# A change to a kernel

A Trainium2 kernel in raw Bass. Each change is traced through the code before it is run; then its result is given, and at the end why.

## The inputs

From the reference program:

~~~python
D_MODEL = 1024
BATCH = 1
SEQ = 512
DEPTH = 2
GROUP_WIDTH = D_MODEL // 4
N_GROUP_HEADS = 4
HEAD_DIM = GROUP_WIDTH // N_GROUP_HEADS
SC_KERNEL = 3
CF_KERNEL = 31
FFN_KERNEL = 3
MOBA_BLOCK = 256
MOBA_TOPK = 3
QUERY_BLOCK = 128
ROPE_THETA = 500000.0
ROPE_DIM = HEAD_DIM // 4
MLA_Q_RANK = 3 * GROUP_WIDTH // 2
MLA_KV_RANK = GROUP_WIDTH // 2
MLA_NOPE_DIM = HEAD_DIM
MLA_ROPE_DIM = HEAD_DIM // 2
MLA_V_DIM = HEAD_DIM
D_FF = ((8 * D_MODEL // 3 + 127) // 128) * 128
EPS = 1e-6
NEG = -1e30
SC_COLS = 3 * GROUP_WIDTH
CF_COLS = 2 * GROUP_WIDTH
MOBA_COLS = 3 * GROUP_WIDTH
MLA_COLS = MLA_Q_RANK + MLA_KV_RANK + MLA_ROPE_DIM
IN_COLS = SC_COLS + CF_COLS + MOBA_COLS + MLA_COLS
SPLITS = (SC_COLS, SC_COLS + CF_COLS, SC_COLS + CF_COLS + MOBA_COLS)
MIX_WIDTH = 4 * GROUP_WIDTH
kernel_name = "hybrid_parallel_conv_moba_mla_block"
_drawn_inputs = setup_inputs
def setup_inputs(seed: int = 0) -> dict:
    key = jax.random.key(seed)
    ks = jax.random.split(key, 20)
    f32 = jnp.float32
    def nrm(k, shape, scale):
        return jax.random.normal(k, shape, f32) * scale
    def gain(k, shape):
        return 1.0 + 0.02 * jax.random.normal(k, shape, f32)
    L = DEPTH
    return {
        "x": jax.random.normal(ks[0], (BATCH, SEQ, D_MODEL), f32),
        "norm_mix_pre": gain(ks[1], (L, D_MODEL)),
        "norm_mix_post": gain(ks[2], (L, D_MODEL)),
        "norm_ffn_pre": gain(ks[3], (L, D_MODEL)),
        "norm_ffn_post": gain(ks[4], (L, D_MODEL)),
        "w_in": nrm(ks[5], (L, D_MODEL, IN_COLS), D_MODEL ** -0.5),
        "conv_a": nrm(ks[6], (L, SC_KERNEL, GROUP_WIDTH), SC_KERNEL ** -0.5),
        "conv_b": nrm(ks[7], (L, CF_KERNEL, GROUP_WIDTH), CF_KERNEL ** -0.5),
        "conv_b_bias": nrm(ks[8], (L, GROUP_WIDTH), 0.01),
        "ln_b_gain": gain(ks[9], (L, GROUP_WIDTH)),
        "ln_b_bias": nrm(ks[10], (L, GROUP_WIDTH), 0.01),
        "mla_q_norm": gain(ks[11], (L, MLA_Q_RANK)),
        "mla_kv_norm": gain(ks[12], (L, MLA_KV_RANK)),
        "w_uq": nrm(ks[13], (L, MLA_Q_RANK, N_GROUP_HEADS * (MLA_NOPE_DIM + MLA_ROPE_DIM)), MLA_Q_RANK ** -0.5),
        "w_ukv": nrm(ks[14], (L, MLA_KV_RANK, N_GROUP_HEADS * (MLA_NOPE_DIM + MLA_V_DIM)), MLA_KV_RANK ** -0.5),
        "w_out": nrm(ks[15], (L, MIX_WIDTH, D_MODEL), MIX_WIDTH ** -0.5),
        "w_ffn_up": nrm(ks[16], (L, D_MODEL, 2 * D_FF), D_MODEL ** -0.5),
        "conv_ffn": nrm(ks[17], (L, FFN_KERNEL, 2 * D_FF), FFN_KERNEL ** -0.5),
        "w_ffn_down": nrm(ks[18], (L, D_FF, D_MODEL), D_FF ** -0.5),
    }
def setup_inputs(seed=0):
    import zlib
    import numpy as np
    out = dict(_drawn_inputs(seed))
    spreads = {}
    factors = {'norm_ffn_post': 3.274,
     'conv_b_bias': 4.33,
     'ln_b_gain': 10.462,
     'ln_b_bias': 35.045,
     'mla_q_norm': 8.0,
     'mla_kv_norm': 8.0}
    for name, (base, spread) in spreads.items():
        noise = np.random.default_rng([zlib.crc32(name.encode()), seed]).standard_normal(out[name].shape)
        drawn = base * np.exp(spread * noise) if base else spread * noise
        out[name] = __import__('jax').numpy.asarray(drawn.astype(out[name].dtype))
    for name, factor in factors.items():
        out[name] = (out[name] * factor).astype(out[name].dtype)
    return out
~~~

## The kernel

This version passes the check below. Parts that the changes do not touch are left out, as marked.

~~~python
import concourse.bass as bass
from concourse import mybir
from contextlib import ExitStack
P = 128
T = 512
TC = T // P
D = 1024
KD = D // P
DEPTH = 2
GW = 256
HEADS = 4
DH = 64
MLA_ROPE = 32
MLA_QK = DH + MLA_ROPE
Q_RANK, KV_RANK = 384, 128
D_FF = 2816
NF = D_FF // P
# ... lines 18 to 21 left out
CF_TAPS, SC_TAPS, FFN_TAPS = 31, 3, 3
# ... lines 23 to 28 left out
SMALL = []
# ... lines 30 to 35 left out
NSMALL = _at
# ... lines 37 to 39 left out
HALFROWS = NTAPROWS // 2
# ... lines 41 to 50 left out
U_OUT = 24
U_UP = U_OUT + KD
U_DOWN = U_UP + 2 * NF
DOWN_PARTS = ((0, 8), (8, 8), (16, 6))
NU = U_DOWN + 3 * KD
RAW, SPLIT = 2, 4
LEAD = 3
G_CF, G_QK, G_V, G_CKV, G_KR, G_CQ, G_SC = 0, 4, 8, 10, 11, 12, 15
G_MQ, G_MK, G_MV, G_PV = 21, 25, 29, 31
G_OUT = 39
G_UP = G_OUT + KD
G_DOWN = G_UP + 2 * NF
NG = G_DOWN + KD
STAT, SCORE0, PT_BANKS = 4, 5, (3, 7)
RING = (0, 1, 2, 3, 5, 6, 7)
def bank_of(g):
    if g < G_PV:
        return RING[g % len(RING)]
    if g < G_OUT:
        return (g - G_PV) % 3
    return (g - (G_OUT if g < G_UP else G_UP if g < G_DOWN else G_DOWN)) % 4
def bank_up(j, first):
    return (5, 6, 7, 3)[j] if first else j
def bank_before(g):
    return max((p + 1 for p in range(g) if bank_of(p) == bank_of(g)), default=0)
EVENTS = ["pre_mix", "ckv", "cq", "ln", "post_mix", "pre_ffn", "post_ffn"]
SQUARES = dict(pre_mix=KD, ln=2, ckv=1, cq=3, post_mix=KD, pre_ffn=KD, post_ffn=KD)
# ... lines 78 to 86 left out
N_EVAC = G_OUT + 2 * NF
N_YEVAC = 2 * KD
N_XH = 2 * KD
CF_VECTOR = {3: 2, 8: 4, 9: 4, 10: 4, 11: 1, 12: 4, 13: 4, 14: 4, 15: 4}
# ... lines 91 to 100 stand in the diff
    ALU = mybir.AluOpType
    ACT = mybir.ActivationFunctionType
    def fp(ap):
        return ap.bitcast(f32)
    with ExitStack() as ctx:
        sem_names = {}
        def sem(name):
            sem_names[name] = ctx.enter_context(nc.semaphore(name))
            return sem_names[name]
        base = -(-nc.sbuf_base // 32) * 32
        at = [base]
        def place(name, shape, dt, offset=None):
            size = 4
            for n in shape[1:]:
                size *= n
            if offset is None:
                offset = at[0]
                at[0] += -(-size // 32) * 32
            return nc.alloc_sbuf_tensor_at(name, shape, dt, offset=offset)
        x = place("x", [P, KD, T], f32)
        xn_at = at[0]
        xn = place("xn", [P, KD, 2, T], f32r)
        slots_at = at[0]
        hid = place("hid", [P, NF, 2, T], f32r)
# ... lines 125 to 127 left out
        ident = place("ident", [P, P], f32)
        ones = place("ones", [P, P], f32)
        causal = place("causal", [P, T], f32)
        rope = place("rope", [P, 2, T], f32)
# ... lines 132 to 134 left out
        gain_next = place("gain_next", [P, KD], f32)
# ... lines 136 to 143 left out
        tmp_at = at[0]
        cf_out = place("cf_out", [P, 2, T], f32, tmp_at)
# ... lines 146 to 152 stand in the diff
        c_g = place("c_g", [P, T], f32, tmp_at + 4160)
        c_v = place("c_v", [P, T], f32, tmp_at + 6208)
        th = place("th", [P, T], f32, tmp_at + 8256)
        assert tmp_at + 10336 + 4096 <= nc.sbuf_usable_end, (tmp_at + 14432, nc.sbuf_usable_end)
        Y_SLOT = dict(a=0, b=2, c=4, d=6)
        QM, KM, VM, VL, CQN, CKVN, PT = 8, 10, 12, 14, 16, 19, 16
        def slot(n):
# ... lines 160 to 170 stand in the diff
        rows = place("rows", [P, DEPTH, 3, P], f32, slot(4))
        out_tok = place("out_tok", [P, TC, D], f32, slot(0))
        y = place("y", [P, KD, 2, T], f32, xn_at)
        ml_q = [xn[:, h, :, :] for h in range(HEADS)]
        ml_k = [xn[:, HEADS + h, :, :] for h in range(HEADS)]
        ps = ctx.enter_context(nc.psum_tensor("ps", [P, 8, T], f32))
        x_in = [sem(f"x_in{c}") for c in range(TC)]
        rows_in = sem("rows_in")
        ident_set = sem("ident_set")
        rope_in = sem("rope_in")
        raw_in = [sem(f"raw_in{s}") for s in range(RAW)]
        hi_done = sem("hi_done")
        lo_done = sem("lo_done")
        down_part = sem("down_part")
        xt_done = sem("xt_done")
        vt_done = sem("vt_done")
        vec_all_set = sem("vec_all_set")
        vec_set = sem("vec_set")
        gain_set = sem("gain_set")
        x_done = sem("x_done")
        xh_done = sem("xh_done")
        xl_done = sem("xl_done")
        group_done = sem("group_done")
        evac = sem("evac")
# ... lines 195 to 207 left out
        cf_sum = sem("cf_sum")
        cf_conv = sem("cf_conv")
# ... lines 210 to 221 stand in the diff
        lat_done = sem("lat_done")
        lat_norm = sem("lat_norm")
# ... lines 224 to 227 left out
        kr_lo = sem("kr_lo")
        kr_spread = sem("kr_spread")
# ... lines 230 to 235 left out
        pt_done = sem("pt_done")
        pt_hi = sem("pt_hi")
        pt_ready = sem("pt_ready")
# ... lines 239 to 303 left out
        def split_hi(act, u, l, i=0, per=0, first=False):
            n = unit_elements(u % NU)
            act.wait_ge(raw_in[u % RAW], l * (NU // RAW * 16) + i * (per // RAW * 16) + 16 * (u // RAW + 1))
            if not first and u >= SPLIT:
                s, count, step = released(u - SPLIT)
                act.wait_ge(s, l * step + i * (per if s is group_done else 2 * per // 3) + count)
            act.activation(wsp[:, u % SPLIT, 0, 0:n], raw[:, u % RAW, 0:n], ACT.Copy).then_inc(hi_done, 1)
        def split_lo(dve, u, l, i=0, per=0):
            n = unit_elements(u % NU)
            dve.wait_ge(hi_done, l * NU + i * per + u + 1)
            dve.tensor_tensor(wsp[:, u % SPLIT, 1, 0:n], raw[:, u % RAW, 0:n], fp(wsp[:, u % SPLIT, 0, 0:n]),
                              ALU.subtract).then_inc(lo_done, 1)
        def col(name, c=0):
            a = VC[name] + c
            return vec[:, a:a + 1]
# ... lines 319 to 362 left out
        def _(pe):
            def product(dst, a, b, start, stop):
                pe.matmul(dst, a[0], b[0], start=start, stop=False, skip_group_check=True)
                pe.matmul(dst, a[0], b[1], start=False, stop=False, skip_group_check=True)
                return pe.matmul(dst, a[1], b[0], start=False, stop=stop, skip_group_check=True)
# ... lines 368 to 381 left out
            def bank_free(l, count):
                pe.wait_ge(evac, l * N_EVAC + count)
# ... lines 384 to 411 left out
            def together(units, groups, l, ready):
                for u in units:
                    weights_ready(u, l)
                for k in range(KD):
                    ready(k)
                    for u, g in zip(units, groups):
                        w = weights(u)
                        bank = bank_of(g) if g < G_UP else bank_up(g - G_UP, True)
                        last = product(ps[:, bank, :], (w[:, 0, k, :], w[:, 1, k, :]), x_pairs[k],
                                       k == 0, k == KD - 1)
# ... lines 422 to 427 stand in the diff
                for c in range(TC):
                    if k == 0:
# ... lines 430 to 440 stand in the diff
                dense(3, 3, bank_of(3), x_pairs, l, between=lambda: stat("pre_mix", l))
                spread("pre_mix", l)
                for g in range(4, G_MQ):
                    if g in (G_V, G_V + 1):
                        weights_ready(U_VAL + 1, l)
                        bank_free(l, bank_before(g))
                        for h in range(2):
                            c = 2 * (g - G_V) + h
                            for k in range(KD):
                                w = weights(U_VAL + k // 4)
                                xk = [xn[:, k, s, c * P:(c + 1) * P] for s in range(2)]
                                last = product(ps[:, bank_of(g), h * GW:(h + 1) * GW], xk,
                                               (w[:, 0, k % 4, :], w[:, 1, k % 4, :]), k == 0, k == KD - 1)
                        last.then_inc(group_done, 1)
                    else:
                        weights_ready(g, l)
# ... lines 457 to 465 stand in the diff
                    if g == 17:
                        spread("cq", l)
# ... lines 468 to 521 left out
                def transposes(t):
                    c = t % TC
                    pe.wait_ge(prob_done, l * N_ATT + t + 1)
                    if t >= 2:
                        pe.wait_ge(pt_ready, l * N_ATT + t - 1)
                    for kc in range(c + 1):
# ... lines 528 to 551 stand in the diff
                    weights_ready(U_OUT + m, l)
                    if m >= 4:
# ... lines 554 to 598 left out
        def _(pool):
# ... lines 600 to 608 left out
            def sums(ev, l):
                for k in range(1, SQUARES[ev] - (ev in POST)):
                    pool.wait_ge(sq_done, l * NSQ + squares_before(ev) + k + 1)
                    if k > 1:
                        pool.wait_ge(add_done, l * NADD + adds_before(ev) + k - 1)
                    pool.tensor_tensor(sq[:, 0, :], sq[:, 0, :], sq[:, 1, :], ALU.add).then_inc(add_done, 1)
            def rsqrt(ev, l):
                pool.wait_ge(var_done, l * NEV + EVENTS.index(ev) + 1)
                pool.tensor_tensor(rstd[:, :], var[:, :], power[:, :], ALU.pow).then_inc(rstd_done, 1)
            pool.wait_ge(ident_set, 6)
            sums("pre_mix", 0)
            with pool.Fori(0, DEPTH) as l:
                rsqrt("pre_mix", l)
                for j in range(1, CF_TAPS):
                    pool.wait_ge(cf_prod, l * CF_TAPS + j + 1)
                    if j > 1:
# ... lines 625 to 631 stand in the diff
        @block.vector
        def _(dve):
            class Steps:
                n, base = 0, 0
                def mark(self, ins):
                    ins.then_inc(v_step, 1)
                    self.n += 1
                def wait(self):
                    dve.wait_ge(v_step, self.base + self.n)
            st = Steps()
            def own(s, count):
                dve.wait_ge(s, count)
            def normed_lo(gain, k, n, l):
# ... lines 645 to 662 stand in the diff
                   .then_inc(var_done, 1)
            def scale_ready(ev, l):
# ... lines 665 to 667 left out
                    dve.wait_ge(scale_done, l * 2 + 2)
                else:
# ... lines 670 to 677 stand in the diff
                dve.tensor_copy(vec[:, :], vec_all[:, l, :]).then_inc(vec_set, 1)
                dve.memset(cf_u[:, :, 0:CF_TAPS - 1], 0.0)
# ... lines 680 to 689 stand in the diff
                def scaled(dst, g, rows_=slice(0, P)):
                    dve.tensor_tensor(dst, ps[rows_, bank_of(g), :], scale_main[rows_, :], ALU.mult)\
                       .then_inc(evac, 1)
                    own(evac, ev_count(g))
                def rotate(e, shuf, half, rows_, g):
                    mask = [(j + half) % (2 * half) if j < 2 * half else j for j in range(32)]
                    src = ps[rows_, bank_of(g), :]
                    dve.tensor_tensor(e, src, rope[rows_, 0, :], ALU.mult)
                    dve.stream_shuffle(shuf, src, mask).then_inc(evac, 1)
                    own(evac, ev_count(g))
                    st.mark(dve.tensor_tensor(shuf, shuf, rope[rows_, 1, :], ALU.mult))
                    st.wait()
# ... lines 702 to 711 stand in the diff
                    dst = hid[:, Y_SLOT["a"] + c]
# ... lines 713 to 719 stand in the diff
                    if G_V < g <= G_V + 2:
                        for j in range(2):
                            c = 2 * (g - 1 - G_V) + j
                            dve.wait_ge(val_hi, l * 6 + 2 * (g - 1 - G_V) + 2)
                            ins = dve.scalar_tensor_tensor(vm[:, 1, c, :],
# ... lines 725 to 727 left out
                            if j:
                                ins.then_inc(evac, 1)
                    if g == G_KR + 2:
# ... lines 731 to 742 stand in the diff
                                                 ALU.mult, ALU.subtract).then_inc(lat_ready, 1)
# ... lines 744 to 765 left out
                    elif g in (1, 3):
# ... lines 767 to 772 left out
                        ins = dve.scalar_tensor_tensor(u, rot[:, c, :], 1.0, u, ALU.add, ALU.mult)
# ... lines 774 to 828 left out
                    for _ in range(CF_VECTOR.get(g, 0)):
# ... lines 830 to 834 left out
                        else:
                            ins = dve.scalar_tensor_tensor(cf_out[:, 0, :], cf_u[:, 0, j:j + T],
# ... lines 837 to 842 left out
                for h in range(HEADS):
                    g, n = G_MQ + h, 4 + h
# ... lines 845 to 891 stand in the diff
                    if t < N_ATT:
                        c = t % TC
                        n = (c + 1) * P
                        dve.wait_ge(ident_set, 6)
                        dve.wait_ge(score_done, l * N_ATT + t + 1)
# ... lines 897 to 903 stand in the diff
                                                 op0=ALU.add, op1=ALU.max, accum_out=rowmax[:, t:t + 1])\
# ... lines 905 to 909 left out
                    if 1 <= t <= N_ATT:
# ... lines 911 to 915 left out
                        dve.tensor_scalar(prob[:, s % NPROB, 0:n], prob[:, s % NPROB, 0:n], rowinv[:, s:s + 1], None,
                                          ALU.mult).then_inc(prob_done, 1)
                    if TRAIL <= t < N_ATT + TRAIL:
                        s = t - TRAIL
# ... lines 920 to 932 stand in the diff
                                          ALU.subtract).then_inc(evac, 1)
                def updates(ev, n0, normed):
                    last = SQUARES[ev] - 1
# ... lines 936 to 941 left out
                    for k in range(KD + 1):
# ... lines 943 to 946 left out
                        if k < KD:
# ... lines 948 to 953 stand in the diff
                                vec_all[:, (l + 1) % DEPTH, VC["norm_mix_pre"]:VC["norm_mix_pre"] + KD])\
                   .then_inc(gain_set, 1)
                dve.memset(e_g[:, 0:FFN_TAPS - 1], 0.0)
# ... lines 957 to 963 stand in the diff
                    for j in range(1, FFN_TAPS):
                        st.wait()
                        ins = dve.scalar_tensor_tensor(dst, src[:, j:j + T], w(j), dst, ALU.mult, ALU.add)
# ... lines 967 to 974 left out
                def ffn_body(i, first):
                    for jj in range(2):
                        p = i * 2 + jj
# ... lines 978 to 984 stand in the diff
                            dve.wait_ge(group_done, l * NG + i * 4 + G_UP + j + 1)
                            dve.tensor_tensor(e[:, FFN_TAPS - 1:], ps[:, bank_up(j, first), :], scale_main[:, :], ALU.mult)\
# ... lines 987 to 1019 left out
        def _(act):
# ... lines 1021 to 1027 left out
            for t in range(2):
                act.dma_start(rows[0:HALFROWS, :, 1 + t, :],
                              v[:, t * HALFROWS * P:(t + 1) * HALFROWS * P].rearrange("l (r c) -> r l c", c=P))\
# ... lines 1031 to 1038 stand in the diff
                elif k >= 2:
                    act.wait_ge(add_done, l * NADD + adds_before(ev) + k - 1)
# ... lines 1041 to 1044 left out
            def group_ready(g, l):
                act.wait_ge(group_done, l * NG + g + 1)
            def normed_hi(gain, k, n, l):
                act.wait_ge(x_done, l * 2 * KD + n + 1)
                act.activation(xn[:, k, 0, :], x[:, k, :], ACT.Copy, scale=gain).then_inc(xh_done, 1)
            act.wait_ge(gain_set, 1)
# ... lines 1051 to 1073 stand in the diff
                        act.wait_ge(evac, l * N_EVAC + g + 1)
                        act.activation(rot[:, c, :], rot[:, c, :], ACT.Tanh, scale=0.5).then_inc(cf_tanh, 1)
# ... lines 1076 to 1084 left out
                    for _ in range(CF_SCALAR.get(g, 0)):
# ... lines 1086 to 1093 left out
                        act.activation(cf_tmp[:, j % 2, :], cf_u[:, 1, j:j + T], ACT.Copy,
                                       scale=col("conv_b", 2 * j + 1)).then_inc(cf_prod, 1)
# ... lines 1096 to 1098 left out
                    if g == G_KR + 1:
                        act.wait_ge(kr_done, l + 1)
                        act.activation(kr[DH:MLA_QK, 0, :], rot[DH:MLA_QK, 0, :], ACT.Copy).then_inc(kr_hi, 1)
# ... lines 1102 to 1108 stand in the diff
                    if g == 16:
                        for j in range(3):
# ... lines 1111 to 1114 left out
                    if g == 19:
                        for j in range(3):
                            act.wait_ge(lat_norm, l * 4 + j + 2)
                            act.activation(hid[:, CQN + j, 0, :], lat[:, j, :], ACT.Copy,
                                           scale=col("mla_q_norm", j)).then_inc(lat_hi, 1)
                    if g == 20:
                        for c in range(2):
# ... lines 1122 to 1153 stand in the diff
                            act.wait_ge(pt_done, l * N_ATT + t - NPROB + 1)
                        if t == 0:
                            act.wait_ge(kr_spread, l * 2 + 2)
                        act.wait_ge(negmax_done, l * N_ATT + t + 1)
# ... lines 1158 to 1179 stand in the diff
                    group_ready(G_OUT + m, l)
                    square("post_mix", m, ps[:, m % 4, :], l)
                    act.activation(y[:, m, 1, :], ps[:, m % 4, :], ACT.Copy, scale=col("norm_mix_post", m))\
                       .then_inc(y_evac, 1)
# ... lines 1184 to 1190 stand in the diff
                    act.activation(hid[:, p, 0, :], c_v[:, :], ACT.Copy).then_inc(f_hi, 1)
                def split_up(i, j):
                    u = U_UP + j + LEAD
                    act.wait_ge(raw_in[u % RAW], l * (NU // RAW * 16) + i * 32 + 16 * (u // RAW + 1))
                    act.wait_ge(group_done, l * NG + i * 4 + G_UP + j)
                    act.activation(wsp[:, u % SPLIT, 0, :], raw[:, u % RAW, :], ACT.Copy).then_inc(hi_done, 1)
# ... lines 1197 to 1206 stand in the diff
                with act.Fori(1, NF // 2) as i:
                    ffn_body(i, False)
# ... lines 1209 to 1260 left out
~~~

## The check

Each version is built for the chip and then run in the instruction-level simulator with its race detector on. The run must end, and the outputs must be finite and agree with the reference within bounds. A version can fail by a data race, a semaphore race, a deadlock, NaN or inf, wrong values, a read of memory that it has not written, or a refusal by the build. The simulator fills memory that was never written with NaN and refuses most reads of bytes that still belong to an earlier tile.

## Change 1, to the kernel above

~~~diff
--- before.py
+++ after.py
@@ -91,10 +91,12 @@
 CF_SCALAR = {3: 1, **{g: 3 for g in range(4, 14)}}
 assert sum(CF_VECTOR.values()) == CF_TAPS and sum(CF_SCALAR.values()) == CF_TAPS
 N_ATT = 2 * HEADS * TC
-V_STEPS = 2 + 1 + (CF_TAPS - 1) + (4 + 1 + 2 + HEADS) + 2 * (1 + SC_TAPS) + 2 + N_ATT + 2 * KD + NF * (2 * FFN_TAPS)
+V_STEPS = 2 + 1 + (CF_TAPS - 1) + (4 + 1 + 2) + 2 * (1 + SC_TAPS) + N_ATT + 2 * KD + NF * (2 * FFN_TAPS)
+SPLIT_AFTER = (1, 2, 5)
 NPROB = 3
 TRAIL = 3
-ATT_TAIL = TRAIL + 2
+VALUES_AFTER = (3, 5, 6)
+ATT_TAIL = TRAIL + 4
 def hybrid_trunk_kernel(nc, inp, rope_tables, out):
     f32 = mybir.dt.float32
     f32r = mybir.dt.float32r
@@ -146,7 +148,7 @@
         sc_u = place("sc_u", [P, T + 2], f32, tmp_at + 4096)
         kr = place("kr", [P, 2, T], f32r, tmp_at + 6176)
         sq = place("sq", [P, 2, T], f32, tmp_at + 10336)
-        sm = place("sm", [P, 2, T], f32, tmp_at)
+        sm = place("sm", [P, 2, T], f32, tmp_at + 10336)
         prob = place("prob", [P, NPROB, T], f32, tmp_at + 4096)
         e_g = place("e_g", [P, T + 2], f32, tmp_at)
         e_v = place("e_v", [P, T + 2], f32, tmp_at + 2080)
@@ -160,11 +162,20 @@
             return slots_at + n * SLOT
         vm = hid[:, VM:VM + 2, :, :].rearrange("p a b t -> p (a b t)").rearrange("p (s c d) -> p s c d", s=2, c=TC)
         vl = hid[:, VL:VL + 2, :, :].rearrange("p a b t -> p (a b t)").rearrange("p (s c d) -> p s c d", s=2, c=TC)
-        pt = hid[:, PT:PT + 4, :, :].rearrange("p a b t -> p (a b) t").rearrange("p (s k) t -> p s k t", s=2)
+        pt_early = hid[:, PT:PT + 2, :, :].rearrange("p a b t -> p (a b t)")\
+            .rearrange("p (n s k t) -> p n s k t", n=2, s=2, k=2)
+        pt_late = hid[:, PT + 2:PT + 6, :, :].rearrange("p a b t -> p (a b t)")\
+            .rearrange("p (n s k t) -> p n s k t", n=2, s=2, k=4)
+        def pt_of(h, c, s):
+            tile = pt_early if c < 2 else pt_late
+            return tile[:, h % 2, s, 0:c + 1, (c % 2) * P:(c % 2 + 1) * P]
         cf_u = place("cf_u", [P, 2, T + CF_TAPS - 1], f32, slot(VL))
         sc_w = place("sc_w", [P, T], f32, slot(VL) + 5120)
         rot = place("rot", [P, 2, T], f32, slot(Y_SLOT["d"]))
         shuf = place("shuf", [P, T], f32, slot(Y_SLOT["d"] + 1))
+        cf_th = place("cf_th", [P, 2, T], f32, slot(Y_SLOT["c"]))
+        ml_shuf = place("ml_shuf", [P, 2, T], f32, slot(Y_SLOT["c"] + 1))
+        ml_rot = place("ml_rot", [P, HEADS, T], f32, slot(Y_SLOT["d"]))
         cf_tmp = place("cf_tmp", [P, 2, T], f32, slot(CQN + 2))
         lat = place("lat", [P, 4, T], f32, slot(20))
         x_tok = place("x_tok", [P, TC, D], f32, slot(0))
@@ -210,12 +221,14 @@
         mean_done = sem("mean_done")
         cf_cent = sem("cf_cent")
         cf_norm = sem("cf_norm")
+        cf_affine = sem("cf_affine")
         cf_swish = sem("cf_swish")
         cf_val = sem("cf_val")
         sc_val = sem("sc_val")
         y_hi = sem("y_hi")
         y_ready = sem("y_ready")
         rot_done = sem("rot_done")
+        rot_sin = sem("rot_sin")
         rot_hi = sem("rot_hi")
         qk_ready = sem("qk_ready")
         val_hi = sem("val_hi")
@@ -422,6 +435,11 @@
                         if k == KD - 1:
                             last.then_inc(group_done, 1)
             pe.wait_ge(ident_set, 6)
+            pe.wait_ge(rows_in, 16 * (len(SMALL) + 2))
+            for l0 in range(DEPTH):
+                for t, (n, c0) in enumerate(((NSMALL, 0), (HALFROWS, NSMALL), (HALFROWS, NSMALL + HALFROWS))):
+                    last = pe.transpose(ps[:, 5 + l0, c0:c0 + n], rows[0:n, l0, t, :], ident[0:n, 0:n])
+                last.then_inc(vt_done, 1)
             for k in range(KD):
                 if k >= 4:
                     pe.wait_ge(x_done, k - 3)
@@ -430,11 +448,6 @@
                         pe.wait_ge(x_in[c], 16)
                     last = pe.transpose(ps[:, k % 4, c * P:(c + 1) * P], x_tok[:, c, k * P:(k + 1) * P], ident[:, :])
                 last.then_inc(xt_done, 1)
-            pe.wait_ge(rows_in, 16 * (len(SMALL) + 2))
-            for l0 in range(DEPTH):
-                for t, (n, c0) in enumerate(((NSMALL, 0), (HALFROWS, NSMALL), (HALFROWS, NSMALL + HALFROWS))):
-                    last = pe.transpose(ps[:, 5 + l0, c0:c0 + n], rows[0:n, l0, t, :], ident[0:n, 0:n])
-                last.then_inc(vt_done, 1)
             with pe.Fori(0, DEPTH) as l:
                 together([0, 1, 2], [0, 1, 2], l, lambda k: pe.wait_ge(xl_done, l * N_XH + k + 1))
                 weights_ready(3, l)
@@ -457,9 +470,9 @@
                         if bank_before(g):
                             bank_free(l, bank_before(g))
                         dense(g, g, bank_of(g), x_pairs, l, m=MLA_QK if g == G_KR else P)
-                    if g == 12:
+                    if g == 13:
                         stat("ckv", l)
-                    if g == 14:
+                    if g == 15:
                         spread("ckv", l)
                     if g == 16:
                         stat("cq", l)
@@ -528,24 +541,34 @@
                         last = pe.transpose(ps[:, PT_BANKS[t % 2], kc * P:(kc + 1) * P],
                                             prob[:, t % NPROB, kc * P:(kc + 1) * P], ident[:, :])
                     last.then_inc(pt_done, 1)
-                def values(h):
+                def values(h, part):
                     g = G_PV + h
-                    pe.wait_ge(pt_ready, l * N_ATT + TC * h + TC)
-                    bank_free(l, bank_before(g) if h >= 3 else G_PV)
+                    late = part > 0
+                    if part < 2:
+                        pe.wait_ge(pt_ready, l * N_ATT + TC * h + (TC if late else 2))
+                    if part == 0:
+                        bank_free(l, bank_before(g) if h >= 3 else G_PV)
                     v = vm if h < HEADS else vl
                     c0 = (h % HEADS) // 2 * P
-                    for kc in range(TC):
-                        last = product(ps[:, bank_of(g), kc * P:T], [v[:, s, kc, c0:c0 + P] for s in range(2)],
-                                       [pt[:, s, kc, kc * P:T] for s in range(2)], kc == 0, kc == TC - 1)
-                    last.then_inc(group_done, 1)
+                    tile, q0, kcs = (pt_late, 2, (0, 1) if part == 1 else (2, 3)) if late else (pt_early, 0, (0, 1))
+                    for kc in kcs:
+                        skip = max(kc - q0, 0) * P
+                        last = product(ps[:, bank_of(g), q0 * P + skip:(q0 + 2) * P],
+                                       [v[:, s, kc, c0:c0 + P] for s in range(2)],
+                                       [tile[:, h % 2, s, kc, skip:2 * P] for s in range(2)],
+                                       kc == 0, kc == q0 + 1)
+                    if part == 2:
+                        last.then_inc(group_done, 1)
                 pe.wait_ge(qk_ready, l * 8 + 4)
                 for t in range(N_ATT + ATT_TAIL):
                     if t < N_ATT:
                         scores(t)
                     if TRAIL <= t < N_ATT + TRAIL:
                         transposes(t - TRAIL)
-                    if t >= TRAIL + 4 and (t - TRAIL) % TC == 0:
-                        values((t - TRAIL) // TC - 1)
+                    for part, after in enumerate(VALUES_AFTER):
+                        h, r = divmod(t - TRAIL - after, TC)
+                        if r == 0 and 0 <= h < 2 * HEADS:
+                            values(h, part)
                 pe.wait_ge(y_ready, l * 4 + 4)
                 bank_free(l, G_OUT)
                 for m in range(KD):
@@ -625,7 +648,30 @@
                         pool.wait_ge(cf_sum, l * (CF_TAPS - 1) + j - 1)
                     pool.tensor_tensor(cf_out[:, 1, :], cf_out[:, 1, :], cf_tmp[:, j % 2, :], ALU.add)\
                         .then_inc(cf_sum, 1)
-                for ev in EVENTS[1:]:
+                for ev in ("ckv", "cq"):
+                    sums(ev, l)
+                    rsqrt(ev, l)
+                sums("ln", l)
+                r = slice(0, MLA_QK)
+                pool.wait_ge(rope_in, l * 32 + 32)
+                for h in range(HEADS + 1):
+                    if h < HEADS:
+                        pool.wait_ge(evac, l * N_EVAC + G_MQ + h + 1)
+                        pool.tensor_tensor(ml_shuf[r, h % 2, :], ml_shuf[r, h % 2, :], rope[r, 1, :], ALU.mult)\
+                            .then_inc(rot_sin, 1)
+                        pool.wait_ge(rot_sin, l * HEADS + h + 1)
+                        pool.tensor_tensor(ml_rot[r, h, :], ml_rot[r, h, :], ml_shuf[r, h % 2, :], ALU.add)\
+                            .then_inc(rot_done, 1)
+                    if h == 1:
+                        rsqrt("ln", l)
+                    if h:
+                        pool.wait_ge(rot_hi, l * 8 + 4 + h)
+                        pool.tensor_tensor(ml_q[h - 1][r, 1, :], ml_rot[r, h - 1, :], fp(ml_q[h - 1][r, 0, :]),
+                                           ALU.subtract).then_inc(qk_ready, 1)
+                for u in range(U_OUT, U_OUT + LEAD):
+                    pool.wait_ge(lo_done, l * NU + u)
+                    split_lo(pool, u, l)
+                for ev in EVENTS[4:]:
                     sums(ev, l)
                     rsqrt(ev, l)
                 sums("pre_mix", l + 1)
@@ -645,18 +691,21 @@
                 dve.wait_ge(xh_done, l * N_XH + n + 1)
                 dve.scalar_tensor_tensor(xn[:, k, 1, :], x[:, k, :], gain, fp(xn[:, k, 0, :]),
                                          ALU.mult, ALU.subtract).then_inc(xl_done, 1)
-            for k in range(KD):
-                dve.wait_ge(xt_done, k + 1)
-                dve.tensor_copy(x[:, k, :], ps[:, k % 4, :]).then_inc(x_done, 1)
             for l0 in range(DEPTH):
                 dve.wait_ge(vt_done, l0 + 1)
                 dve.tensor_copy(vec_all[:, l0, :], ps[:, 5 + l0, 0:NVEC]).then_inc(vec_all_set, 1)
             own(vec_all_set, DEPTH)
             dve.tensor_copy(gain_next[:, :], vec_all[:, 0, VC["norm_mix_pre"]:VC["norm_mix_pre"] + KD])\
                .then_inc(gain_set, 1)
-            own(gain_set, 1)
-            for u in range(LEAD):
-                split_lo(dve, u, 0)
+            for k in range(KD + 1):
+                if k < KD:
+                    dve.wait_ge(xt_done, k + 1)
+                    dve.tensor_copy(x[:, k, :], ps[:, k % 4, :]).then_inc(x_done, 1)
+                if k:
+                    own(x_done, k)
+                    normed_lo(gain_next[:, k - 1:k], k - 1, k - 1, 0)
+                if k in SPLIT_AFTER:
+                    split_lo(dve, SPLIT_AFTER.index(k), 0)
             def event_var(ev, l):
                 dve.wait_ge(stat_done, l * NEV + EVENTS.index(ev) + 1)
                 dve.tensor_scalar(var[:, :], ps[:, STAT, 0:TC], 1.0 / WIDTH[ev], EPS, ALU.mult, ALU.add)\
@@ -670,8 +719,6 @@
                     dve.wait_ge(spread_done, l * NEV + EVENTS.index(ev) + 1)
             def group_ready(g, l):
                 dve.wait_ge(group_done, l * NG + g + 1)
-            for k in range(KD):
-                normed_lo(gain_next[:, k:k + 1], k, k, 0)
             with dve.Fori(0, DEPTH) as l:
                 st.base, st.n = l * V_STEPS, 0
                 dve.wait_ge(vec_all_set, 2)
@@ -680,10 +727,12 @@
                 st.mark(dve.memset(sc_u[:, 0:SC_TAPS - 1], 0.0))
                 own(vec_set, l + 1)
                 split_lo(dve, 3, l)
+                split_lo(dve, 4, l)
                 event_var("pre_mix", l)
                 dve.wait_ge(rstd_done, l * NEV + 1)
                 dve.tensor_copy(rstd_mix[:, :], rstd[:, :]).then_inc(mix_set, 1)
                 own(mix_set, l + 1)
+                split_lo(dve, 5, l)
                 scale_ready("pre_mix", l)
                 def ev_count(g):
                     return l * N_EVAC + g + 1
@@ -702,10 +751,7 @@
                     return dve.tensor_tensor(e, e, shuf, ALU.add)
                 def rot_lo(n):
                     dve.wait_ge(rot_hi, l * 8 + n + 1)
-                    if n < 4:
-                        dst, e = hid[:, (QM, KM, QM + 1, KM + 1)[n]], rot[:, n % 2, :]
-                    else:
-                        dst, e = xn[0:MLA_QK, n - 4], rot[0:MLA_QK, n % 2, :]
+                    dst, e = hid[:, (QM, KM, QM + 1, KM + 1)[n]], rot[:, n % 2, :]
                     dve.tensor_tensor(dst[:, 1, :], e, fp(dst[:, 0, :]), ALU.subtract).then_inc(qk_ready, 1)
                 def group_a_lo(c):
                     dve.wait_ge(y_hi, l * 4 + c + 1)
@@ -713,7 +759,7 @@
                     dve.tensor_tensor(dst[:, 1, :], sc_w[:, :], fp(dst[:, 0, :]), ALU.subtract).then_inc(y_ready, 1)
                 cf_j = 0
                 for g in range(G_MQ):
-                    if g >= 1:
+                    if g >= 3:
                         split_lo(dve, g + LEAD, l)
                     if g == G_V + 1:
                         rot_lo(3)
@@ -731,12 +777,12 @@
                         dve.wait_ge(kr_hi, l + 1)
                         dve.tensor_tensor(kr[DH:MLA_QK, 1, :], rot[DH:MLA_QK, 0, :], fp(kr[DH:MLA_QK, 0, :]),
                                           ALU.subtract).then_inc(kr_lo, 1)
-                    if g in (13, 17):
-                        event_var("ckv" if g == 13 else "cq", l)
-                    if g == 15:
+                    if g in (14, 17):
+                        event_var("ckv" if g == 14 else "cq", l)
+                    if g == 16:
                         scale_ready("ckv", l)
                         dve.tensor_tensor(lat[:, 3, :], lat[:, 3, :], ps[:, STAT, :], ALU.mult).then_inc(lat_norm, 1)
-                    if g == 17:
+                    if g == 18:
                         dve.wait_ge(lat_hi, l * 4 + 1)
                         dst = hid[:, CKVN]
                         dve.scalar_tensor_tensor(dst[:, 1, :], lat[:, 3, :], col("mla_kv_norm"), fp(dst[:, 0, :]),
@@ -845,47 +891,30 @@
                     r = slice(0, MLA_QK)
                     if h == 0:
                         own(sc_val, l * 2 + 2)
-                    elif h == 1:
-                        own(y_ready, l * 4 + 2)
-                    else:
-                        own(qk_ready, l * 8 + n - 1)
+                    elif h >= 2:
+                        dve.wait_ge(rot_done, l * 8 + n - 1)
                     group_ready(g, l)
-                    rotate(rot[r, n % 2, :], shuf[r, :], 16, r, g)\
-                        .then_inc(rot_done, 1)
+                    dve.tensor_tensor(ml_rot[r, h, :], ps[r, bank_of(g), :], rope[r, 0, :], ALU.mult)
+                    dve.stream_shuffle(ml_shuf[r, h % 2, :], ps[r, bank_of(g), :],
+                                       [(j + 16) % 32 for j in range(32)]).then_inc(evac, 1)
                     if h == 0:
                         group_a_lo(1)
-                    else:
-                        rot_lo(n - 1)
                     if h == 1:
                         event_var("ln", l)
-                rot_lo(7)
                 scale_ready("ln", l)
                 for c in range(2):
-                    st.mark(dve.tensor_tensor(cf_out[:, c, :], cf_out[:, c, :], ps[:, STAT, :], ALU.mult))
-                st.wait()
-                for c in range(2):
-                    dve.tensor_scalar(cf_out[:, c, :], cf_out[:, c, :], col("ln_b_gain", c),
-                                      col("ln_b_bias", c), ALU.mult, ALU.add).then_inc(cf_norm, 1)
+                    dve.tensor_tensor(cf_out[:, c, :], cf_out[:, c, :], ps[:, STAT, :], ALU.mult).then_inc(cf_norm, 1)
                 for h in range(HEADS):
                     g = G_MK + h
                     dve.wait_ge(kn_hi, l * 4 + h + 1)
                     dve.tensor_tensor(ml_k[h][0:DH, 1, :], ps[0:DH, bank_of(g), :], fp(ml_k[h][0:DH, 0, :]),
                                       ALU.subtract).then_inc(evac, 1)
-                for c in range(2):
-                    dve.wait_ge(cf_swish, l * 2 + c + 1)
-                    dve.scalar_tensor_tensor(cf_out[:, c, :], cf_u[:, c, 0:T], 1.0, cf_out[:, c, :],
-                                             ALU.add, ALU.mult).then_inc(cf_val, 1)
                 for half in range(2):
                     g = G_MV + half
                     dve.wait_ge(val_hi, l * 6 + 5 + half)
                     dve.tensor_tensor(vl[:, 1, 2 * half:2 * half + 2, :],
                                       ps[:, bank_of(g), :].rearrange("p (c d) -> p c d", c=2),
                                       fp(vl[:, 0, 2 * half:2 * half + 2, :]), ALU.subtract).then_inc(evac, 1)
-                for c in range(2):
-                    dve.wait_ge(y_hi, l * 4 + c + 3)
-                    dst = hid[:, Y_SLOT["b"] + c]
-                    dve.scalar_tensor_tensor(dst[:, 1, :], cf_out[:, c, :], 0.5, fp(dst[:, 0, :]),
-                                             ALU.mult, ALU.subtract).then_inc(y_ready, 1)
                 def head_rows(h):
                     return slice(DH * (h % 2), DH * (h % 2) + DH)
                 for t in range(N_ATT + ATT_TAIL):
@@ -897,7 +926,7 @@
                         if t >= 2:
                             dve.wait_ge(exp_done, l * N_ATT + t - 1)
                         if t == 0:
-                            own(y_ready, l * 4 + 4)
+                            own(evac, l * N_EVAC + G_PV)
                         dve.memset(negmax[:, t:t + 1], 0.0)
                         dve.tensor_tensor_reduce(out=sm[:, t % 2, 0:n], in0=ps[:, SCORE0 + t % 2, 0:n],
                                                  in1=causal[:, T - n:T], scale=1.0, scalar=-3e38,
@@ -920,13 +949,21 @@
                         c = s % TC
                         dve.wait_ge(pt_hi, l * N_ATT + s + 1)
                         src = ps[:, PT_BANKS[s % 2], 0:(c + 1) * P].rearrange("p (k t) -> p k t", t=P)
-                        dve.tensor_tensor(pt[:, 1, 0:c + 1, c * P:(c + 1) * P], src,
-                                          fp(pt[:, 0, 0:c + 1, c * P:(c + 1) * P]), ALU.subtract)\
+                        dve.tensor_tensor(pt_of(s // TC, c, 1), src, fp(pt_of(s // TC, c, 0)), ALU.subtract)\
                            .then_inc(pt_ready, 1)
-                    if t in (2, 4, 6):
-                        split_lo(dve, U_OUT + t // 2 - 1, l)
-                    if t >= TRAIL + 5 and (t - TRAIL - 1) % TC == 0:
-                        h = (t - TRAIL - 1) // TC - 1
+                    if t in (1, 2):
+                        c = t - 1
+                        dve.wait_ge(cf_swish, l * 2 + c + 1)
+                        dve.scalar_tensor_tensor(cf_out[:, c, :], cf_th[:, c, :], 1.0, cf_out[:, c, :],
+                                                 ALU.add, ALU.mult).then_inc(cf_val, 1)
+                    if t in (5, 6):
+                        c = t - 5
+                        dve.wait_ge(y_hi, l * 4 + c + 3)
+                        dst = hid[:, Y_SLOT["b"] + c]
+                        dve.scalar_tensor_tensor(dst[:, 1, :], cf_out[:, c, :], 0.5, fp(dst[:, 0, :]),
+                                                 ALU.mult, ALU.subtract).then_inc(y_ready, 1)
+                    h, r = divmod(t - TRAIL - VALUES_AFTER[2] - 1, TC)
+                    if r == 0 and 0 <= h < 2 * HEADS:
                         dst = hid[head_rows(h), Y_SLOT["c"] + h // 2]
                         dve.wait_ge(pv_hi, l * 2 * HEADS + h + 1)
                         dve.tensor_tensor(dst[:, 1, :], ps[head_rows(h), bank_of(G_PV + h), :], fp(dst[:, 0, :]),
@@ -948,6 +985,7 @@
                             st.wait()
                             dve.tensor_tensor(x[:, k, :], x[:, k, :], y[:, k, 1, :], ALU.add).then_inc(x_done, 1)
                             own(x_done, KD + l * 2 * KD + n0 + k + 1)
+                dve.wait_ge(lo_done, l * NU + U_OUT + LEAD)
                 for m in range(KD):
                     split_lo(dve, U_OUT + m + LEAD, l)
                 dve.tensor_copy(gain_next[:, :],
@@ -957,7 +995,9 @@
                 st.mark(dve.memset(e_v[:, 0:FFN_TAPS - 1], 0.0))
                 updates("post_mix", 0, lambda k: normed_lo(col("norm_ffn_pre", k), k, KD + k, l))
                 split_lo(dve, U_UP + LEAD, l)
+                split_lo(dve, U_UP + LEAD + 1, l)
                 event_var("pre_ffn", l)
+                split_lo(dve, U_UP + LEAD + 2, l)
                 scale_ready("pre_ffn", l)
                 def taps(dst, src, w, last):
                     st.mark(dve.tensor_scalar(dst, src[:, 0:T], w(0), None, ALU.mult))
@@ -978,7 +1018,7 @@
                         for half, (e, cc) in enumerate(((e_g, c_g), (e_v, c_v))):
                             j = 2 * jj + half
                             u = U_UP + j + LEAD
-                            if not (first and j == 0):
+                            if not (first and j < 3):
                                 dve.wait_ge(hi_done, l * NU + i * 4 + u + 1)
                                 dve.tensor_tensor(wsp[:, u % SPLIT, 1, :], raw[:, u % RAW, :],
                                                   fp(wsp[:, u % SPLIT, 0, :]), ALU.subtract).then_inc(lo_done, 1)
@@ -1031,8 +1071,6 @@
                    .then_inc(rows_in, 16)
             rope_v = [r.rearrange("s p t -> p s t") for r in rope_tables]
             act.dma_start(rope[:, :, :], rope_v[0]).then_inc(rope_in, 16)
-            for u in range(LEAD):
-                split_hi(act, u, 0, first=True)
             def square(ev, k, src, l):
                 if k == 0 and not (isinstance(l, int) and l == 0):
                     act.wait_ge(stat_done, l * NEV + EVENTS.index(ev))
@@ -1051,23 +1089,26 @@
             for k in range(KD):
                 normed_hi(gain_next[:, k:k + 1], k, k, 0)
                 square("pre_mix", k, x[:, k, :], 0)
+                if k + 1 in SPLIT_AFTER:
+                    split_hi(act, SPLIT_AFTER.index(k + 1), 0, first=True)
             with act.Fori(0, DEPTH) as l:
                 act.wait_ge(vec_set, l + 1)
-                split_hi(act, 3, l)
+                for u in (3, 4, 5):
+                    split_hi(act, u, l)
                 copy_scale("pre_mix", l)
                 def rot_hi_part(n):
                     act.wait_ge(rot_done, l * 8 + n + 1)
                     if n < 4:
                         dst, e = hid[:, (QM, KM, QM + 1, KM + 1)[n]], rot[:, n % 2, :]
                     else:
-                        dst, e = xn[0:MLA_QK, n - 4], rot[0:MLA_QK, n % 2, :]
+                        dst, e = xn[0:MLA_QK, n - 4], ml_rot[0:MLA_QK, n - 4, :]
                     act.activation(dst[:, 0, :], e, ACT.Copy).then_inc(rot_hi, 1)
                 def group_a_hi(c):
                     act.wait_ge(sc_val, l * 2 + c + 1)
                     act.activation(hid[:, Y_SLOT["a"] + c, 0, :], sc_w[:, :], ACT.Copy).then_inc(y_hi, 1)
                 cf_j = 0
                 for g in range(G_MQ):
-                    if g >= 1:
+                    if g >= 3:
                         split_hi(act, g + LEAD, l)
                     if g in (0, 2):
                         c = g // 2
@@ -1102,7 +1143,7 @@
                     if g == 12:
                         act.wait_ge(evac, l * N_EVAC + G_CKV + 1)
                         square("ckv", 0, lat[:, 3, :], l)
-                    if g == 16:
+                    if g == 17:
                         act.wait_ge(lat_norm, l * 4 + 1)
                         act.activation(hid[:, CKVN, 0, :], lat[:, 3, :], ACT.Copy, scale=col("mla_kv_norm"))\
                            .then_inc(lat_hi, 1)
@@ -1122,32 +1163,39 @@
                             act.wait_ge(cf_cent, l * 2 + c + 1)
                             square("ln", c, cf_out[:, c, :], l)
                 group_a_hi(1)
-                for h in range(HEADS):
-                    rot_hi_part(4 + h)
+                act.wait_ge(kr_lo, l + 1)
+                act.wait_ge(group_done, l * NG + G_MQ)
+                for s in range(2):
+                    act.activation(xn[DH:MLA_QK, HEADS:2 * HEADS, s, :],
+                                   fp(kr[DH:MLA_QK, s, :]).unsqueeze(1).to_broadcast([MLA_ROPE, HEADS, T]),
+                                   ACT.Copy).then_inc(kr_spread, 1)
+                rot_hi_part(4)
                 for h in range(HEADS):
                     group_ready(G_MK + h, l)
                     act.activation(ml_k[h][0:DH, 0, :], ps[0:DH, bank_of(G_MK + h), :], ACT.Copy).then_inc(kn_hi, 1)
-                    if h == 1:
-                        for c in range(2):
-                            act.wait_ge(cf_norm, l * 2 + c + 1)
-                            act.activation(cf_u[:, c, 0:T], cf_out[:, c, :], ACT.Tanh, scale=0.5)\
-                               .then_inc(cf_swish, 1)
-                for c in range(2):
-                    act.wait_ge(cf_val, l * 2 + c + 1)
-                    act.activation(hid[:, Y_SLOT["b"] + c, 0, :], cf_out[:, c, :], ACT.Copy, scale=0.5)\
-                       .then_inc(y_hi, 1)
                 for half in range(2):
                     group_ready(G_MV + half, l)
                     act.activation(vl[:, 0, 2 * half:2 * half + 2, :],
                                    ps[:, bank_of(G_MV + half), :].rearrange("p (c d) -> p c d", c=2),
                                    ACT.Copy).then_inc(val_hi, 1)
-                act.wait_ge(kr_lo, l + 1)
-                for s in range(2):
-                    act.activation(xn[DH:MLA_QK, HEADS:2 * HEADS, s, :],
-                                   fp(kr[DH:MLA_QK, s, :]).unsqueeze(1).to_broadcast([MLA_ROPE, HEADS, T]),
-                                   ACT.Copy).then_inc(kr_spread, 1)
-                act.dma_start(rope[:, :, :], rope_v[0]).then_inc(rope_in, 16)
+                for c in range(2):
+                    act.wait_ge(cf_norm, l * 2 + c + 1)
+                    act.activation(cf_out[:, c, :], cf_out[:, c, :], ACT.Identity, scale=col("ln_b_gain", c),
+                                   bias=col("ln_b_bias", c)).then_inc(cf_affine, 1)
+                for c in range(2):
+                    act.wait_ge(cf_affine, l * 2 + c + 1)
+                    act.activation(cf_th[:, c, :], cf_out[:, c, :], ACT.Tanh, scale=0.5).then_inc(cf_swish, 1)
+                rot_hi_part(5)
                 for t in range(N_ATT + ATT_TAIL):
+                    if TRAIL <= t < N_ATT + TRAIL:
+                        s = t - TRAIL
+                        h, c = divmod(s, TC)
+                        if c == 0 and h >= 2:
+                            group_ready(G_PV + h - 2, l)
+                        act.wait_ge(pt_done, l * N_ATT + s + 1)
+                        act.activation(pt_of(h, c, 0),
+                                       ps[:, PT_BANKS[s % 2], 0:(c + 1) * P].rearrange("p (k t) -> p k t", t=P),
+                                       ACT.Copy).then_inc(pt_hi, 1)
                     if t < N_ATT:
                         n = (t % TC + 1) * P
                         if t >= NPROB:
@@ -1158,22 +1206,23 @@
                         act.activation(prob[:, t % NPROB, 0:n], sm[:, t % 2, 0:n], ACT.Exp, bias=negmax[:, t:t + 1],
                                        scale=MOBA_SCALE if t < N_ATT // 2 else MLA_SCALE,
                                        accum_out=rowsum[:, t:t + 1]).then_inc(exp_done, 1)
-                    if TRAIL <= t < N_ATT + TRAIL:
-                        s = t - TRAIL
-                        h, c = divmod(s, TC)
-                        if c == 0 and h >= 1:
-                            group_ready(G_PV + h - 1, l)
-                        act.wait_ge(pt_done, l * N_ATT + s + 1)
-                        act.activation(pt[:, 0, 0:c + 1, c * P:(c + 1) * P],
-                                       ps[:, PT_BANKS[s % 2], 0:(c + 1) * P].rearrange("p (k t) -> p k t", t=P),
-                                       ACT.Copy).then_inc(pt_hi, 1)
-                    if t in (2, 4, 6):
-                        split_hi(act, U_OUT + t // 2 - 1, l)
-                    if t >= TRAIL + 5 and (t - TRAIL - 1) % TC == 0:
-                        h = (t - TRAIL - 1) // TC - 1
-                        r = slice(DH * (h % 2), DH * (h % 2) + DH)
+                    if t in (3, 4):
+                        c = t - 3
+                        act.wait_ge(cf_val, l * 2 + c + 1)
+                        act.activation(hid[:, Y_SLOT["b"] + c, 0, :], cf_out[:, c, :], ACT.Copy, scale=0.5)\
+                           .then_inc(y_hi, 1)
+                    if t in (5, 6):
+                        rot_hi_part(t + 1)
+                    if t in (7, 8, 9):
+                        split_hi(act, U_OUT + t - 7, l)
+                    if t == 8:
+                        act.wait_ge(rot_done, l * 8 + 8)
+                        act.dma_start(rope[:, :, :], rope_v[0]).then_inc(rope_in, 16)
+                    h, r = divmod(t - TRAIL - VALUES_AFTER[2] - 1, TC)
+                    if r == 0 and 0 <= h < 2 * HEADS:
+                        rr = slice(DH * (h % 2), DH * (h % 2) + DH)
                         group_ready(G_PV + h, l)
-                        act.activation(hid[r, Y_SLOT["c"] + h // 2, 0, :], ps[r, bank_of(G_PV + h), :], ACT.Copy)\
+                        act.activation(hid[rr, Y_SLOT["c"] + h // 2, 0, :], ps[rr, bank_of(G_PV + h), :], ACT.Copy)\
                            .then_inc(pv_hi, 1)
                 for m in range(KD):
                     split_hi(act, U_OUT + m + LEAD, l)
@@ -1184,7 +1233,8 @@
                 for k in range(KD):
                     normed_hi(col("norm_ffn_pre", k), k, KD + k, l)
                     square("pre_ffn", k, x[:, k, :], l)
-                split_hi(act, U_UP + LEAD, l)
+                for u in range(U_UP + LEAD, U_UP + LEAD + 3):
+                    split_hi(act, u, l)
                 copy_scale("pre_ffn", l)
                 def hidden_hi(p):
                     act.wait_ge(f_done, l * NF + p + 1)
@@ -1197,10 +1247,11 @@
                 def ffn_body(i, first):
                     for jj in range(2):
                         p = i * 2 + jj
+                        if not first:
+                            split_up(i, 2 * jj)
                         if not (first and jj == 0):
-                            split_up(i, 2 * jj)
                             hidden_hi(p - 1)
-                        split_up(i, 2 * jj + 1)
+                            split_up(i, 2 * jj + 1)
                         act.wait_ge(c_gate, l * NF + p + 1)
                         act.activation(th[:, :], c_g[:, :], ACT.Tanh, scale=0.5).then_inc(tanh_done, 1)
                 ffn_body(0, True)
~~~

### Trace

1. Hunks in order.
- Constants: `V_STEPS` loses HEADS and 2. `SPLIT_AFTER` and `VALUES_AFTER` are new, and `ATT_TAIL` becomes 7.
- Placement: `sm` moves onto `sq`. `pt` becomes `pt_early` and `pt_late`. New names are `cf_th` (slot 4), `ml_shuf` (slot 5) and `ml_rot` (slots 6, 7).
- Semaphores: `cf_affine` and `rot_sin`.
- PE: vector transposes come first, ckv stat/spread move 12/14 to 13/15, and `values` is in three parts.
- Pool: MLA rotation, q low parts and three U_OUT low splits.
- DVE: prologue interleaved, splits 4 and 5 early, ckv events at g 14/16/18, MLA rotation shortened, group b moved into attention, up splits early.
- ACT: matching moves, affine as Identity, `kr_spread` earlier, ckv high part at g 17, rope reload at t 8.

2. Is the prologue ordered? PE waits `rows_in`, writes banks 5 and 6, then x uses banks 0 to 3. DVE at k=1 copies x[1], passes `own(x_done, 1)`, then `normed_lo` waits `xh_done` 1. The removed `own(gain_set, 1)` mattered for DVE reading its own `gain_next`, but ACT raises `xh_done` only after `gain_set` 1, so the write is still ordered. Units 0, 1, 2 are split after k=1, 2, 5 on both engines, in the same order. No cycle appears.

3. Unit counts. ACT does 3, 4, 5 and then g+3 from g=3, which gives 6 to 23. DVE does 3, 4, then 5, then the same. Unit 5 needs early groups released, which PE finishes in `together` without any scale. In the FFN, 35, 36, 37 come early. The first body skips j<3 on DVE, and ACT's first split there is `split_up(0, 3)`, unit 38. The sequences agree.

4. `lo_done` now has two incrementers. Pool waits `l*NU + 24`, then 25, 26, before its splits, and DVE waits `l*NU + 27` before unit 27. The increments are totally ordered. The operands are SBUF only, so GpSimd may take them.

5. MLA rotation. DVE writes `ml_rot` and shuffles into `ml_shuf[h%2]`, and `evac` covers both. Pool waits `evac` G_MQ+h+1, multiplies, waits `rot_sin`, adds, and raises `rot_done`. DVE at h=2 waits 8l+5 and at h=3 waits 8l+6, so each reused shuffle half is free. Pool at h=1 calls `rsqrt("ln")`, whose variance DVE produces after its own h=1, which needs nothing later from Pool. ACT `rot_hi_part(5)` comes after `cf_norm`, which needs only that rsqrt. Parts 6 and 7 come at t=5 and 6. The rope reload waits `rot_done` 8l+8, after Pool's last rope read. There is no deadlock.

6. Are the MLA q low parts ordered before the scores of heads 2 and 3? They are now on Pool. The wait inside `scores` is left out, so nothing is concluded. `rot_done` 8l+8 covers only heads 0 and 1.

7. Overlays. `sm` over `sq`: DVE's `event_var("ln")` waits the PE stat that read `sq`, and the post-mix squares follow ACT's last exp. `vl` over `cf_u`: ACT writes after group 29, which needs evac 23, past all taps. `kr_spread` writes xn after `group_done` 21, so no projection still reads xn. `cf_th` in slot 4 is read at t=1, 2, and head 0's output goes there at t=10.

8. `pt`. Early holds 2·2·2·256 = 2048 words, slots 16 and 17. Late holds 4096 words, slots 18 to 21. Head 0: part 0 at t=6 (columns 0:256, kc 0 and 1, with kc 1 skipping 128), part 1 at t=8 (256:512, kc 0, 1), part 2 at t=9 (kc 2, then kc 3 skipping 128). The part 1 start clears the bank's written bits, as the Trainium skill's PSUM page says, but columns 0:256 are already complete and their data stays. Head 7 ends at t=37 and its low part is at 38, the last trip of 39. ACT reuses a buffer for head h only after group h-2. All counts hold.

9. The statistics bank. `STAT` is bank 4, shared by every event. DVE reads it in `dve.tensor_tensor(lat[:, 3, :], lat[:, 3, :], ps[:, STAT, :], ALU.mult).then_inc(lat_norm, 1)`, now at g == 16, after the spread that PE issues at g == 15. PE then runs group 16 and issues `stat("cq", l)`, which writes bank 4, since `event_var` reads `ps[:, STAT, 0:TC]`. What holds that write behind DVE's read?

10. Before the change, ACT at g == 16 first ran `act.wait_ge(lat_norm, l * 4 + 1)`, and only then the loop `if g == 16: for j in range(3)`, where the cq squares stand. The chain was: DVE read, `lat_norm`, ACT, `sq_done`, Pool sums, PE stat. Now the `lat_norm` wait is at g == 17, after those squares. The first cq `square` waits `stat_done` for ckv, which PE raised at g=13, before the spread.

11. Other chains for l=0. Group 16 is in bank RING[2], previous group 9, so it needs evac 10. Weights 16 need `lo_done` 17, which DVE gave at g=13. Pool's `sums("cq")` follows `rsqrt("ckv")`, which needs DVE's variance at g=14 only. The latents cq squares read come from groups 12 to 14, so their evacuation, counts 13 to 15, precedes DVE's g=16 multiply. Nothing printed reaches forward to `lat_norm` 1. The later events keep their chain: at g == 19 ACT waits `lat_norm` j+2 before the ln squares at 20, and the ln read is covered by `cf_norm`.

12. The bodies of `stat` and `spread` are left out, as are the exact lines of the cq loop. A wait on `lat_norm` there would close this. The printed pattern orders the bank through ACT, and the change removed that link. The PSUM page says PE writing while VectorE reads one bank and quadrant is a collision unless a semaphore orders them. PE may run group 16 before stat, but issue distance is no order.

13. Weighing. The strongest finding is PE's cq statistic writing bank 4, unordered with DVE's read of the ckv spread there. It falls in layer 0, before attention, so it would be met first. The score reads of q for heads 2 and 3 are a weaker doubt. Everything else balances. The forecast is a data race on the PSUM statistics bank, with doubt left by the unseen `stat` body.

Verdict before the run: it fails with a data race (chance of passing: 38 in 100).

### Result

The version failed with a data race.

~~~text
PsumBankConflict: PSUM bank conflict (core 0): PE WRITE(ps) and the earlier DVE READ(ps) both use PSUM bank 2, partitions 0-31, and nothing orders them: the earlier instruction is DVE instruction #18 and engine PE is only synchronized with DVE instructions through #17.
Prior Instruction I-3669 : DVE TensorCopy wait:S[xt_done]>=7 out=[dt.float32@x_49_set+3072:[[4096, 128], [1, 512]]] in=[dt.float32@ps_set+1024:[[4096, 128], [1, 512]]]  update:S[x_done]++1
Current Instruction I-667 :  PE Matmult out=[dt.float32@ps_set+1024:[[4096, 128], [1, 512]]] in=[dt.float32r@xn_50_set:[[8192, 128], [1, 512]], dt.float32r@wsp_53_set+4096:[[8192, 128], [1, 128]]] start_tensor_calc=True stop_tensor_calc=False tile_size=(128, 128) tile_position=(0, 0) 
~~~

## Trying a fix

PE's matmult (I-667) starts group 2 in bank 2 while DVE instruction #18, the copy of `x[:, 6, :]` that waits `xt_done` 7, may still read that bank: 6 % 4 is 2. Counting from the two `vec_all` copies, #17 is the low split of unit 2, issued at k == 5. PE very likely learns of it through `weights_ready`, whose body is left out. Its `xl_done` 1 is older still, and the transposes' waits end at `x_done` 4. Before the change every copy preceded the first `normed_lo`; the merged `for k in range(KD + 1)` loop removed that order. PE must wait for the copies before `together`; one wait before the Fori keeps the interleaving. The same slip, a PE write after an unawaited DVE read, may stand at bank 4: moving ACT's `lat_norm` wait to g == 17 leaves `stat("cq", l)` unordered with the multiply at g == 16 unless the left-out `stat` body waits.

~~~diff
--- before.py
+++ after.py
@@ -449,4 +449,5 @@
                     last = pe.transpose(ps[:, k % 4, c * P:(c + 1) * P], x_tok[:, c, k * P:(k + 1) * P], ident[:, :])
                 last.then_inc(xt_done, 1)
+            pe.wait_ge(x_done, KD)
             with pe.Fori(0, DEPTH) as l:
                 together([0, 1, 2], [0, 1, 2], l, lambda k: pe.wait_ge(xl_done, l * N_XH + k + 1))
@@ -476,4 +477,5 @@
                         spread("ckv", l)
                     if g == 16:
+                        pe.wait_ge(lat_norm, l * 4 + 1)
                         stat("cq", l)
                     if g == 17:
~~~

`x_done` 8 follows all eight DVE copies, so banks 0 to 3 are free before the first product, and none of those copies needs anything from `together`. The `lat_norm` wait needs only the spread PE issued at g == 15 and earlier groups, so it should add no cycle. No increment changes, so the counts stay. What remains is a second hidden fault, chiefly the left-out wait of `scores` on the q low parts that Pool now writes. Chance of passing: 73 in 100.

The patched version passed the check.

The run confirms that the `x_done` wait cures the bank 2 race; the patched version was not run on a chip. `KD - 1` would do: `together` leaves bank 3 alone, and `dense(3, ...)` follows `xl_done` 8. PE gives up starting its first products beside DVE's last copies. The `lat_norm` wait rests on the left-out `stat` and cq lines, and no run tested it alone, so neither its need nor a bank 4 fault is shown.

## Why change 1 failed

A PE write to a bank must be ordered after the last VectorE read of it: the Trainium skill's PSUM page says that two engines accessing one bank and quadrant at once collide, and that a semaphore must keep them apart. Before the change the first `xl_done` implied that all eight copies had read their banks, so `together` needed no wait of its own. After it, by the message, PE is ordered only with DVE instructions through #17, and the copy of x[6] is #18. A matmul that came early could also overwrite the transposed x[6] in bank 2 before it is copied, so a chip could be harmed (not run).

The trace in hindsight. A data race was reached by a wrong cause: the trace blamed bank 4 in steps 9 to 13. Step 2 had the interleaved prologue and checked the `gain_next` write, the unit order and cycles, but never which bank reads `xl_done` 1 still implied.
Step 2, "after k=1, 2, 5 on both engines": ACT tests `k + 1 in SPLIT_AFTER`, so k=0, 1, 4 there.
Step 13, "Everything else balances": bank 2 did not; "it would be met first" is false too, since the prologue's race came before it.
Steps 9 to 13 rest on the unseen `stat` and cq loop. The failing run reported nothing on bank 4, and the patched version has a wait there, so its pass does not show whether one was missing. Step 6's doubt raised no objection from the check.

To carry over. When a loop of PSUM copies is interleaved with later work on the same engine, recheck each semaphore whose early count used to imply that every copy was done, bank by bank, against the next PE write to those banks.
